# A change to a kernel

A Trainium2 kernel in Tile. Each change is traced through the code before it is run; then its result is given, and at the end why.

## The inputs

From the reference program:

~~~python
D_MODEL = 1024
BATCH = 1
SEQ = 256
DEPTH = 2
HEAD_DIM = 64
Q_BLOCK = 128
GLA_HEADS = 4
GLA_DK = 64
GLA_DV = 128
GLA_GATE_RANK = 16
GLA_GATE_TAU = 16.0
GLA_CHUNK = 64
DSA_HEADS = 8
IDX_HEADS = 8
IDX_DIM = 64
DSA_TOPK_MAX = 256
FOX_HEADS = 8
FORGET_BIAS_MEAN = 2.0
DIL_HEADS = 8
DIL_PATTERNS = ((128, 1), (512, 4), (2048, 16))
REL_BUCKETS = 32
REL_MAX_DIST = 2048
REL_HEADS = 8
D_FF = 2816
N_EXPERTS = 8
TOP_K = 2
D_FF_EXPERT = 3584
ALPHA = (2 * DEPTH) ** 0.25
BETA = (8 * DEPTH) ** -0.25
LN_EPS = 1e-5
AB_SPLITS = (GLA_HEADS * GLA_DK, GLA_HEADS * GLA_DK, GLA_HEADS * GLA_DV, GLA_HEADS * GLA_DV, GLA_GATE_RANK,
             DSA_HEADS * HEAD_DIM, DSA_HEADS * HEAD_DIM, DSA_HEADS * HEAD_DIM,
             IDX_HEADS * IDX_DIM, IDX_DIM, IDX_HEADS)
CD_SPLITS = (FOX_HEADS * HEAD_DIM, FOX_HEADS * HEAD_DIM, FOX_HEADS * HEAD_DIM, FOX_HEADS,
             DIL_HEADS * HEAD_DIM, DIL_HEADS * HEAD_DIM, DIL_HEADS * HEAD_DIM)
W_AB = sum(AB_SPLITS)
def setup_inputs(seed=0):
    out = dict(first_inputs(seed))
    for name, value in second_inputs(seed + 1).items():
        if name != "x":
            out[name + "_2"] = value
    return out
def setup_inputs(seed=0):
    import zlib
    import numpy as np
    out = dict(_drawn_inputs(seed))
    spreads = {}
    factors = {'b_gate_a': 4.054,
     'g_norm_a': 8.0,
     'b_forget': 33.664,
     'mix_norm_g_2': 5.167,
     'conv_b_2': 9.813,
     'conv_ln_g_2': 18.81,
     'conv_ln_b_2': 19.562,
     'ffn_norm_g_2': 3.972,
     'final_norm_g_2': 7.738}
    for name, (base, spread) in spreads.items():
        noise = np.random.default_rng([zlib.crc32(name.encode()), seed]).standard_normal(out[name].shape)
        drawn = base * np.exp(spread * noise) if base else spread * noise
        out[name] = jnp.asarray(drawn.astype(out[name].dtype))
    for name, factor in factors.items():
        out[name] = (out[name] * factor).astype(out[name].dtype)
    return out
~~~

## The kernel

This version passes the check below. Parts that the changes do not touch are left out, as marked.

~~~python
import math
from contextlib import ExitStack
import numpy as np
import concourse.bass as bass
import concourse.tile as tile
from concourse import mybir
from concourse._compat import with_exitstack
F32 = mybir.dt.float32
F32R = mybir.dt.float32r
BF16 = mybir.dt.bfloat16
I32 = mybir.dt.int32
U32 = mybir.dt.uint32
AF = mybir.ActivationFunctionType
ALU = mybir.AluOpType
AX = mybir.AxisListType
P = 128
D = 1024
T = 256
NEG = -1e30
ALPHA = 4.0 ** 0.25
FF = 2816
FFE = 3584
NE = 8
R_RAW = 3
N_SPLIT = 3
AHEAD = 2
NATIVE2 = ()
class Stream:
    def __init__(self, tc, raw_pool, pool, blocks, n_raw=R_RAW, n_split=N_SPLIT, ahead=AHEAD, native=()):
        self.tc, self.nc = tc, tc.nc
        self.raw_slots = [(raw_pool, "wraw")] * n_raw
        self.split_slots = [pool] * n_split
        self.blocks, self.native = blocks, native
        self.base_ahead = ahead
        self.ready, self.raws = [], []
        self.n_raw = self.n_used = 0
        self.more_raw = self.more_split = ([], 0)
        self.first = False
    def more(self, blocks, *pools):
        self.more_raw = ([(p, t) for p, t, n in pools for _ in range(n)], self.n_used + blocks)
    def wider(self, blocks, pool, n):
        self.more_split = ([pool] * n, self.n_used + blocks)
    @staticmethod
    def _slot(base, more, i):
        slots = base + more[0] if i < more[1] else base
        return slots[i % len(slots)]
    def _load(self):
        pool, tag = self._slot(self.raw_slots, self.more_raw, self.n_raw)
        raw = pool.tile([P, 2048], F32, tag=tag, name="wraw")
        for c in self._parts(self.n_raw):
            self.nc.sync.dma_start(raw[:, c], self.blocks[self.n_raw][:, c])
        self.n_raw += 1
        self.raws.append(raw)
    def _parts(self, i):
        return [slice(0, 2048)] if i else [slice(0, 1024), slice(1024, 2048)]
    def _split(self):
        nc = self.nc
        i = self.n_used + len(self.ready)
        raw = self.raws.pop(0)
        if i in self.native:
            self.ready.append((raw, None))
            return
        pool = self._slot(self.split_slots, self.more_split, i)
        wh = pool.tile([P, 2048], F32R, tag="wh", name="wh")
        wl = pool.tile([P, 2048], F32R, tag="wl", name="wl")
        for c in self._parts(i):
            nc.scalar.activation(wh[:, c], raw[:, c], AF.Copy)
            nc.vector.tensor_tensor(wl[:, c], raw[:, c], wh[:, c].bitcast(F32), op=ALU.subtract)
        self.ready.append((wh, wl))
    def take(self):
        if self.first:
            with self.tc.high_priority():
                self._fill()
        else:
            self._fill()
        self.n_used += 1
        return self.ready.pop(0)
    def _fill(self):
        n = len(self.blocks)
        deep = len(self.raw_slots)
        if self.n_used < self.more_raw[1]:
            deep = max(deep, min(deep + len(self.more_raw[0]), self.more_raw[1] - self.n_used))
        while self.n_raw < min(self.n_used + deep, n):
            self._load()
        ahead = self.base_ahead
        if self.n_used < self.more_split[1]:
            ahead += len(self.more_split[0])
        while self.n_used + len(self.ready) < min(self.n_used + 1 + ahead, self.n_raw):
            self._split()
@with_exitstack
def tile_model(ctx, tc, io, out, upto=None):
    nc = tc.nc
    cp = ctx.enter_context(tc.tile_pool(name="cp", bufs=1))
    xp = ctx.enter_context(tc.tile_pool(name="xp", bufs=6))
    rawp = ctx.enter_context(tc.tile_pool(name="rawp", bufs=R_RAW))
    wp = ctx.enter_context(tc.tile_pool(name="wp", bufs=N_SPLIT))
    sp = ctx.enter_context(tc.tile_pool(name="sp", bufs=4))
    ps = ctx.enter_context(tc.tile_pool(name="ps", bufs=1, space=bass.MemoryType.PSUM))
    def ffn_order(w1, w3, w2, n, lag=1):
        r = []
        for j in range(n):
            r += [w1[j], w3[j]]
            if j >= lag:
                r.append(w2[j - lag])
        return r + [w2[j] for j in range(n - lag, n)]
    NF, NM = FF // 256, FFE // 256
# ... lines 107 to 111 left out
    order += moe_order
    second = len(order)
    order += [io["w_in2"][i] for i in range(10)] + [io["w_out2"][i] for i in range(4)]
    order += ffn_order(io["w1_2"], io["w3_2"], io["w2_2"], NF)
    ws = Stream(tc, rawp, wp, order, native=[second + i for i in NATIVE2])
    groups = {"acc": (0, 1, 2, 3), "mm": (4, 5, 6, 7), "lg4": (0, 1, 2, 3), "lg": (2, 3), "ppt": (4, 5), "po": (6,),
              "pj": (7,), "acc0": (0, 1), "acc1": (2, 3)}
    turns = {g: 0 for g in groups}
    def bank(group, name):
        i = groups[group][turns[group] % len(groups[group])]
        turns[group] += 1
        return ps.tile([P, 512], F32, tag="bank%d" % i, name=name)
    def mmt(name="mm"):
        return bank("mm", name)
    def mm(o, l, r, start, stop):
        nc.tensor.matmul(o, l, r, start=start, stop=stop, skip_group_check=True)
    def mm3(o, lh, ll, rh, rl, start, stop):
        mm(o, lh, rh, start, False)
        mm(o, lh, rl, False, False)
        mm(o, ll, rh, False, stop)
    def split_to(oh, ol, src):
        nc.scalar.activation(oh, src, AF.Copy)
        nc.vector.tensor_tensor(ol, src, oh.bitcast(F32), op=ALU.subtract)
    def tok(tt):
        return slice(tt * P, (tt + 1) * P)
    def half(nh):
        return slice(nh * 512, (nh + 1) * 512)
    def load_const(pool, name):
        ap = io[name]
        t = pool.tile(list(ap.shape), F32, tag=name, name=name, bufs=1)
        nc.gpsimd.dma_start(t, ap)
        return t
    def bcast(pool, ap, name):
        t = pool.tile([P, D], F32, tag=name, name=name, bufs=1)
        nc.gpsimd.dma_start(t, ap.partition_broadcast(P))
        return t
    def ln_params(pool, gi):
        return bcast(pool, io["ln_g"][gi], "lng"), bcast(pool, io["ln_b"][gi], "lnb")
    def transpose_tile(src, tt, oh, ol, full=None, group="mm"):
        for kk in range(2):
            pt = bank(group, "ptr")
            for j in range(4):
                k = kk * 4 + j
                nc.tensor.transpose(pt[:, tok(j)], src[:, tok(k)], ident)
            v = pt.rearrange("p (j t) -> p j t", j=4)
            ks = slice(kk * 4, kk * 4 + 4)
            split_to(oh[:, ks, tok(tt)], ol[:, ks, tok(tt)], v)
            if full is not None:
                nc.scalar.activation(full[:, ks, tok(tt)], v, AF.Copy)
    def new_xT():
        h = xp.tile([P, 8, T], F32R, tag="b8", name="xTh")
        l = xp.tile([P, 8, T], F32R, tag="b8", name="xTl")
        return h, l
    def new_oT():
        h = xp.tile([P, 8, T], F32R, tag="b8", name="oTh")
        l = xp.tile([P, 8, T], F32R, tag="b8", name="oTl")
        return h, l
    def take8():
        return [w if w is None else w.rearrange("p (k n) -> p k n", k=8) for w in ws.take()]
    def take2():
        return [w.rearrange("p (k n) -> p k n", k=2) for w in ws.take()]
    def proj_cols(xT, full=None, group="mm"):
        wh, wl = take8()
        o = bank(group, "pc")
        for ct in range(2):
            for k in range(8):
                oc = o[:, ct * 256:(ct + 1) * 256]
                if wl is None:
                    mm(oc, wh[:, k, tok(ct)], full[:, k, :], k == 0, k == 7)
                else:
                    mm3(oc, wh[:, k, tok(ct)], wl[:, k, tok(ct)], xT[0][:, k, :], xT[1][:, k, :], k == 0, k == 7)
        return o.rearrange("p (c t) -> p c t", c=2)
    def proj_tok(xT, n=1, group="mm"):
        w_ = [take8() for _ in range(n)]
        o_ = [bank(group, "pt") for _ in range(n)]
        for tt in range(2):
            for (wh, wl), o in zip(w_, o_):
                for k in range(8):
                    mm3(o[:, tt * 256:(tt + 1) * 256], xT[0][:, k, tok(tt)], xT[1][:, k, tok(tt)],
                        wh[:, k, :], wl[:, k, :], k == 0, k == 7)
        o_ = [o.rearrange("p (c t) -> p c t", c=2) for o in o_]
        return o_ if n > 1 else o_[0]
    def proj_small(xT, w, name):
        o = mmt("psm")
        for k in range(8):
            for i, (a, b) in enumerate(((0, 0), (0, 1), (1, 1), (1, 0))):
                mm(o[:8, :T], w[a][:, k, :], xT[b][:, k, :], k == 0 and i == 0, k == 7 and i == 3)
        s_ = sp.tile([8, T], F32, tag="psm", name="psm", bufs=1)
        nc.vector.tensor_copy(s_, o[:8, :T])
        r = mmt(name)[:, :16].rearrange("p (t h) -> p t h", t=2)
        for tt in range(2):
            nc.tensor.transpose(r[:, tt, :], s_[:, tok(tt)], ident[:8, :8])
        return r
    def out_mms(acc, oT, w, k0, tt, first, last):
        for kk in range(2):
            for nh in range(2):
                mm3(acc[nh], oT[0][:, k0 + kk, tok(tt)], oT[1][:, k0 + kk, tok(tt)],
                    w[0][:, kk, half(nh)], w[1][:, kk, half(nh)], first and kk == 0, last and kk == 1)
    def new_acc(t):
        return [bank("acc%d" % t, "acc%d" % nh) for nh in range(2)]
    def rstd_of(var, eps, scale=1.0, n=1):
        v = sp.tile([P, n], F32, tag="rs_a%d" % n, name="rs_a")
        nc.gpsimd.tensor_scalar(v, var, scale, eps, op0=ALU.mult, op1=ALU.add)
        r = sp.tile([P, n], F32, tag="rs_b%d" % n, name="rs_b")
        nc.gpsimd.tensor_tensor(r, v, mhalf[:, :n], op=ALU.pow)
        return r
    def residual_ln(pool, x, acc, params, xn, tt, xT):
        with tc.high_priority():
            _residual_ln(pool, x, acc, params, xn, tt, xT)
    def _residual_ln(pool, x, acc, params, xn, tt, xT):
        g, b = params
        r = pool.tile([P, D], F32, tag="r", name="r", bufs=2)
        s2 = sp.tile([P, 2], F32, tag="s2", name="s2")
# ... lines 225 to 227 left out
        nmu = sp.tile([P, 1], F32, tag="nmu", name="nmu")
        nc.vector.scalar_tensor_tensor(nmu, s2[:, 0:1], s2[:, 1:2], mrow, op0=ALU.add, op1=ALU.mult)
        ss = sp.tile([P, 1], F32, tag="ss", name="ss")
        nc.scalar.activation(xn[:, tt], r, AF.Square, bias=nmu, scale=1.0, accum_out=ss)
        rs = rstd_of(ss, 1e-5, 1.0 / D)
        for nh in range(2):
            c = half(nh)
            nc.vector.scalar_tensor_tensor(r[:, c], r[:, c], nmu, g[:, c], op0=ALU.add, op1=ALU.mult)
            nc.vector.scalar_tensor_tensor(xn[:, tt, c], r[:, c], rs, b[:, c], op0=ALU.mult, op1=ALU.add)
        transpose_tile(xn[:, tt], tt, *xT, group="acc%d" % tt)
    def rms_tile(pool, h, g, o):
        ss = sp.tile([P, 1], F32, tag="ss", name="ss")
        nc.scalar.activation(o, h, AF.Square, accum_out=ss)
        rs = rstd_of(ss, 1e-6, 1.0 / D)
        nc.vector.scalar_tensor_tensor(o, h, rs, g, op0=ALU.mult, op1=ALU.mult)
    def ffn(fp, fr, fw, xT, n, finish):
        accs = [new_acc(0), new_acc(1)]
        ws.more(3 * n, (fr, "wraw", 4))
        ws.wider(3 * n, fw, 1)
        ws.first = False
        def silu(h1):
            s1 = fp.tile([P, 2, 256], F32, tag="s1", name="s1")
            nc.scalar.activation(s1, h1, AF.Silu)
            return s1
        def gate(s1, h3):
            a = fp.tile([P, 2, 256], F32, tag="a", name="a")
            nc.vector.tensor_tensor(a, s1, h3, op=ALU.mult)
            return a
        def turn(a):
            pt = mmt("pa")
            for ft in range(2):
                for tt in range(2):
                    nc.tensor.transpose(pt[:, tok(ft * 2 + tt)], a[:, tt, tok(ft)], ident)
            ah = fp.tile([P, 2, T], F32R, tag="ah", name="ah")
            al = fp.tile([P, 2, T], F32R, tag="al", name="al")
            split_to(ah, al, pt.rearrange("p (f t) -> p f t", f=2))
            return ah, al
        h1, h3 = proj_tok(xT, 2)
        a = gate(silu(h1), h3)
        for j in range(1, n):
            s1 = silu(proj_tok(xT))
            aT = turn(a)
            a = gate(s1, proj_tok(xT))
            w = take2()
            if j < n - 1:
                for tt in range(2):
                    out_mms(accs[tt], aT, w, 0, tt, j == 1, False)
        w1 = take2()
        out_mms(accs[0], aT, w, 0, 0, False, False)
        aT1 = turn(a)
        out_mms(accs[0], aT1, w1, 0, 0, False, True)
        finish(0, accs[0])
        out_mms(accs[1], aT, w, 0, 1, False, False)
        out_mms(accs[1], aT1, w1, 0, 1, False, True)
        finish(1, accs[1])
    def make_rows(mk, oh, table, which):
        pb = mmt("pb")
        mm(pb[:8, :384], tabs[:, table, :], oh, True, True)
        sb = mk([8, 384], "sb")
        nc.vector.tensor_copy(sb, pb[:8, :384])
        scr = tc.dram_tile([8, 384], F32, name="scr%d" % which)
        nc.gpsimd.dma_start(scr, sb)
        rows = tc.dram_tile([P, 3072], F32, name="rows%d" % which)
        nc.gpsimd.dma_start(rows, scr.rearrange("h m -> (h m)").partition_broadcast(P))
        return rows
    def load_strip(pool, rows):
        st = pool.tile([P, 8, 256], F32, tag="strip", name="strip")
        src = bass.AP(tensor=rows.tensor, offset=rows.offset + 127, ap=[[3071, P], [384, 8], [1, 256]])
        nc.gpsimd.dma_start(st, src)
        return st
    def attention(mk, mkT, qT, kT, v, strip, extra, oT, k0, lg="lg", on_act=False):
        zs = {}
        def scores(tt, q):
            S = P * (tt + 1)
            lgs = [bank(lg, "lg").rearrange("p (i s) -> p i s", i=2) for _ in range(2)]
            for i in range(2):
                hp = 2 * q + i
                for j in range(2):
                    r = slice(j * 64, j * 64 + 64)
                    mm(lgs[j][:, i, :S], qT[r, hp, tok(tt)], kT[r, hp, :S], True, extra is None)
                if extra:
                    for j in range(2):
                        l, r = extra(hp * 2 + j, tt)
                        mm(lgs[j][:, i, :S], l, r, False, True)
            zs[tt, q] = []
            for j in range(2):
                z = mk([P, 2, 256], "z")
                mx = sp.tile([P, 2], F32, tag="mx", name="mx")
                nm = sp.tile([P, 2], F32, tag="nm", name="nm")
                sm = sp.tile([P, 2], F32, tag="sm", name="sm")
                rs = sp.tile([P, 2], F32, tag="rsm", name="rsm")
                for i in range(2):
                    h = (2 * q + i) * 2 + j
                    nc.vector.tensor_tensor_reduce(z[:, i, :S], lgs[j][:, i, :S], strip(h)[:, 256 - S:], 1.0, -3e38,
                                                   op0=ALU.add, op1=ALU.max, accum_out=mx[:, i:i + 1])
                nc.vector.tensor_scalar(nm, mx, -1.0, None, op0=ALU.mult)
                for i in range(2):
                    nc.scalar.activation(z[:, i, :S], z[:, i, :S], AF.Exp, bias=nm[:, i:i + 1], scale=1.0,
                                         accum_out=sm[:, i:i + 1])
                nc.vector.reciprocal(rs, sm)
                for i in range(2):
                    if on_act:
                        nc.scalar.activation(z[:, i, :S], z[:, i, :S], AF.Copy, scale=rs[:, i:i + 1])
                    else:
                        nc.vector.tensor_scalar(z[:, i, :S], z[:, i, :S], rs[:, i:i + 1], None, op0=ALU.mult)
                zs[tt, q].append(z)
        def values(tt, q):
            pTs = []
            for z in zs.pop((tt, q)):
                pt = bank("ppt", "ppt")
                for i in range(2):
                    for st in range(tt + 1):
                        nc.tensor.transpose(pt[:, tok(i * (tt + 1) + st)], z[:, i, tok(st)], ident)
                pT = mkT([P, 4 * P], "pT")
                n = 2 * (tt + 1) * P
                nc.scalar.activation(pT[:, :n], pt[:, :n], AF.Copy)
                pTs.append(pT)
            po = bank("po", "po")[:, :T].rearrange("p (i t) -> p i t", i=2)
            for i in range(2):
                for st in range(tt + 1):
                    for j in range(2):
                        h = (2 * q + i) * 2 + j
                        mm(po[j * 64:(j + 1) * 64, i, :], v[:, st, h * 64:(h + 1) * 64],
                           pTs[j][:, tok(i * (tt + 1) + st)], st == 0, st == tt)
            c = slice(k0 + 2 * q, k0 + 2 * q + 2)
            split_to(oT[0][:, c, tok(tt)], oT[1][:, c, tok(tt)], po)
        return scores, values
    STEPS = ((0, 0), (0, 1), (1, 0), (1, 1))
    class Mix:
        def __init__(self, oT, finish):
            self.oT, self.finish = oT, finish
            self.w, self.acc = [], [None, None]
        def part(self, tt, i):
            if i == 0:
                self.acc[tt] = new_acc(tt)
            if i == len(self.w):
                self.w.append(take2())
            out_mms(self.acc[tt], self.oT, self.w[i], 2 * i, tt, i == 0, i == 3)
            if i == 3:
                self.finish(tt, self.acc[tt])
    def neg_log_sigmoid(mk, o, xin, shape):
        ab, e, u, c = [mk(shape, "ls" + n) for n in ("ab", "e", "u", "c")]
        eng = nc.vector
        nc.scalar.activation(ab, xin, AF.Abs)
        nc.scalar.activation(c, xin, AF.Copy)
        nc.scalar.activation(e, ab, AF.Exp, scale=-1.0)
        eng.tensor_tensor(ab, ab, c, op=ALU.subtract)
        eng.tensor_scalar(u, e, 1.0, None, op0=ALU.add)
        eng.tensor_scalar(c, u, -1.0, None, op0=ALU.add)
        eng.tensor_tensor(e, e, c, op=ALU.subtract)
        nc.scalar.activation(u, u, AF.Ln)
        nc.scalar.activation(c, u, AF.Exp, scale=-1.0)
# ... lines 380 to 383 left out
    def stop(name, t):
        if upto == name:
            for tt in range(2):
                nc.sync.dma_start(out[tok(tt), :], t[:, tt, :])
            return True
        return False
    x = xp.tile([P, 2, D], F32, tag="b8", name="x0")
    ident = cp.tile([P, P], F32, tag="ident", name="ident")
    with tc.high_priority():
        nc.sync.dma_start(x[:, 0], io["x"][0:P, :])
        nc.sync.dma_start(ident, io["c_ident"])
        nc.sync.dma_start(x[:, 1], io["x"][P:2 * P, :])
    mhalf = cp.tile([P, 4], F32, tag="mhalf", name="mhalf")
    nc.gpsimd.memset(mhalf, -0.5)
    mrow = cp.tile([P, 1], F32, tag="mrow", name="mrow")
    nc.gpsimd.memset(mrow, -1.0 / D)
    xT = new_xT()
    for tt in range(2):
# ... lines 402 to 405 left out
    nident = cp.tile([P, P], BF16, tag="nident", name="nident")
    nc.vector.tensor_scalar(nident, ident, NEG, None, op0=ALU.mult)
    with tc.tile_pool(name="l0", bufs=1) as lp:
        def t2(shape, name):
            return lp.tile(shape, F32, tag="t2", name=name, bufs=4)
        oT = new_oT()
        sel = lp.tile([P, 2, 256], BF16, tag="sel", name="sel")
        qT = lp.tile([P, 4, T], F32, tag="qT", name="qT")
        kT = lp.tile([P, 4, T], F32, tag="kT", name="kT")
        vb = lp.tile([P, 2, 512], F32, tag="vb", name="vb")
        with tc.tile_pool(name="gla", bufs=1) as gp:
            def g2(shape, name):
                return gp.tile(shape, F32, tag="g2", name=name, bufs=4)
# ... lines 419 to 421 left out
            gnorm = gp.tile([P, P], F32, tag="gnorm", name="gnorm")
            nc.gpsimd.dma_start(gnorm, io["g_norm"].partition_broadcast(P))
            oh = t2([33, 384], "oh")
            nc.gpsimd.dma_start(oh, io["c_oh"][:, 0, :])
            ws.first = True
            misc = proj_cols(xT)
            kiT = gp.tile([P, T], F32, tag="kiT", name="kiT")
            nc.scalar.activation(kiT, misc[:, 0, :], AF.Copy)
            gw = gp.tile([P, T], F32, tag="gw", name="gw")
            nc.gpsimd.memset(gw[0:32, :], 1.0)
            nc.vector.tensor_copy(gw[0:16, :], misc[0:16, 1, :])
            nc.vector.tensor_copy(gw[32:40, :], misc[32:40, 1, :])
            qiT = gp.tile([P, 4, T], F32, tag="qiT", name="qiT")
# ... lines 435 to 437 left out
            wi = gp.tile([P, 2, 8], F32, tag="wi", name="wi")
# ... lines 439 to 444 left out
            for tt in range(2):
                S = P * (tt + 1)
                sc = gp.tile([P, 256], F32, tag="sc", name="sc", bufs=2)
# ... lines 448 to 463 left out
                for r in range(8):
                    m8 = sp.tile([P, 8], F32, tag="m8", name="m8")
# ... lines 466 to 476 left out
            nc.scalar.activation(qaT, proj_cols(xT), AF.Copy, scale=0.125)
            nc.scalar.activation(kaT, proj_cols(xT), AF.Copy)
            va = gp.tile([P, 2, 512], F32, tag="va", name="va")
            for i in range(2):
                nc.scalar.activation(va[:, :, i * 256:(i + 1) * 256], proj_tok(xT), AF.Copy)
            sg = gp.tile([P, 2, 512], F32, tag="sg", name="sg")
            for i in range(2):
# ... lines 484 to 487 left out
            for tt in range(2):
                QK = gp.tile([P, 2, 7, P], F32, tag="QK", name="QK")
                QX = gp.tile([P, 2, P], F32, tag="QX", name="QX", bufs=2)
                E2 = gp.tile([P, 2, 8, P], F32, tag="E2", name="E2")
                for pr in range(2):
                    gt = g[:, tt, tok(pr)]
                    for hf in range(2):
                        pe = mmt("pe")
                        if hf == 0:
                            mm(pe, gt, cE[:, 0:4, :], True, True)
                        else:
                            mm(pe[:, :384], gt, cE[:, 4:7, :], True, True)
                            mm(pe[:, 384:], gt, cE[:, 7 + tt, :], True, True)
                        nc.scalar.activation(E2[:, pr, hf * 4:(hf + 1) * 4, :], pe.rearrange("p (l t) -> p l t", l=4), AF.Exp)
                for lv in range(7):
# ... lines 503 to 506 left out
                    nc.vector.tensor_tensor(ov[:, :, :, 1, :], ev[:, :, :, 1, :], qv[:, :, :, 1, :], op=ALU.mult)
                nc.vector.tensor_tensor(QX, E2[:, :, 7, :], (kaT if tt == 0 else qaT)[:, :, tok(tt)], op=ALU.mult)
                xl.append(QX)
                at = t2([P, 4, P], "AT")
                nc.gpsimd.memset(at, 0.0)
                for lp2 in range(4):
                    pas = [bank("acc", "pA").rearrange("p (l a t) -> p l a t", l=2, a=2) for _ in range(2)]
                    for l in range(2):
                        lv = lp2 * 2 + l
                        for pr in range(2):
                            for j in range(2):
                                r = slice(j * 64, j * 64 + 64)
                                if lv < 7:
                                    mm(pas[j][:, l, pr, :], QK[r, pr, lv, :], QK[r, pr, lv, :], True, True)
                                else:
                                    mm(pas[j][:, l, pr, :], kaT[r, pr, tok(tt)], qaT[r, pr, tok(tt)], True, True)
                    for j in range(2):
# ... lines 524 to 528 left out
            for i in range(2):
                nc.scalar.activation(qT[:, 2 * i:2 * i + 2, :], proj_cols(xT), AF.Copy, scale=0.125)
            cross = g2([P, 4, P], "cross")
            pxs = [mmt("pX")[:, :T].rearrange("p (a t) -> p a t", a=2) for _ in range(2)]
# ... lines 533 to 538 left out
            for tt in range(2):
# ... lines 540 to 545 left out
                ss = sp.tile([P, 4], F32, tag="ssg", name="ssg")
                o_s = g2([P, 4, P], "o_s")
                sq = g2([P, P], "sq")
                nc.scalar.activation(o_s, po.rearrange("p (h v) -> p h v", h=4), AF.Copy)
                for h in range(4):
                    nc.scalar.activation(sq, o_s[:, h, :], AF.Square, accum_out=ss[:, h:h + 1])
                rs = rstd_of(ss, 1e-5, 1.0 / P, n=4)
                for h in range(4):
                    nc.vector.scalar_tensor_tensor(o_s[:, h, :], o_s[:, h, :], rs[:, h:h + 1], sg[:, tt, tok(h)],
                                                   op0=ALU.mult, op1=ALU.mult)
                pt = mmt("pgt")
                for h in range(4):
                    nc.tensor.transpose(pt[:, tok(h)], o_s[:, h, :], ident)
                split_to(oT[0][:, 0:4, tok(tt)], oT[1][:, 0:4, tok(tt)], pt.rearrange("p (h t) -> p h t", h=4))
            for i in range(2):
                nc.scalar.activation(kT[:, 2 * i:2 * i + 2, :], proj_cols(xT), AF.Copy)
        with tc.tile_pool(name="t0", bufs=1) as tp, tc.tile_pool(name="t0w", bufs=2) as wo:
            lnp = ln_params(tp, 0)
            oh = tp.tile([33, 2, 384], F32, tag="oh", name="oh")
            nc.gpsimd.dma_start(oh, io["c_oh"][:, 1:3, :])
            ws.wider(6, wo, 2)
            xn = xp.tile([P, 2, D], F32, tag="b8", name="xn")
            xT2 = new_xT()
            scores, values = attention(t2, lambda sh, n: tp.tile(sh, F32, tag="r", name=n, bufs=2), qT, kT, vb,
                                       lambda h: strip[:, h, :], lambda h, tt: (nident, sel[:, tt, :P * (tt + 1)]), oT, 4)
            mix = Mix(oT, lambda tt, acc: residual_ln(tp, x, acc, lnp, xn, tt, xT2))
            for i in range(2):
                scores(0, i)
                nc.scalar.activation(vb[:, :, i * 256:(i + 1) * 256], proj_tok(xT, group="pj"), AF.Copy)
            values(0, 0)
            mix.part(0, 0)
# ... lines 577 to 579 left out
            scores(1, 1)
            ws.first = False
            mix.part(0, 2)
            values(1, 0)
# ... lines 584 to 588 left out
            x = xn
            rows += [make_rows(t2, oh[:, i, :], i, i + 1) for i in range(2)]
    if stop("l0mix", x):
        return
    with tc.tile_pool(name="f0", bufs=2) as fp, tc.tile_pool(name="f0r", bufs=4) as fr, tc.tile_pool(name="f0w", bufs=1) as fw:
        lnp = ln_params(fp, 1)
        xn = xp.tile([P, 2, D], F32, tag="b8", name="xn")
# ... lines 596 to 600 left out
    with tc.tile_pool(name="l1", bufs=1) as lp:
        def t2(shape, name):
            return lp.tile(shape, F32, tag="t2", name=name, bufs=6)
        strip = load_strip(lp, rows[1])
        oT = new_oT()
        ws.first = True
        with tc.tile_pool(name="fox", bufs=1) as gp:
            cF = load_const(gp, "c_F")
            bf = gp.tile([P, 8], F32, tag="bf", name="bf")
# ... lines 610 to 612 left out
            wfh = gp.tile([P, 8, 8], F32R, tag="wfh", name="wfh")
            wfl = gp.tile([P, 8, 8], F32R, tag="wfl", name="wfl")
            split_to(wfh, wfl, wfr)
            R16 = gp.tile([16, 256], F32, tag="R16", name="R16")
            L16 = gp.tile([16, 8, 256], F32, tag="L16", name="L16")
            def forget():
                pf = proj_small(xT, (wfh, wfl), "pf")
                fb = gp.tile([P, 2, 8], F32, tag="fb", name="fb")
                nc.vector.tensor_tensor(fb, pf, bf[:, None, :].to_broadcast([P, 2, 8]), op=ALU.add)
                L = gp.tile([P, 2, 2, 16], F32, tag="L", name="L")
                nc.gpsimd.memset(L, 0.0)
                neg_log_sigmoid(lambda sh, n: gp.tile(sh, F32, tag=n, name=n), L[:, :, 0, 0:8], fb, [P, 2, 8])
                nc.vector.tensor_scalar(L[:, :, 1, 8:16], L[:, :, 0, 0:8], -1.0, None, op0=ALU.mult)
                for s, o in ((0, None), (1, None)):
# ... lines 627 to 629 left out
                    if s == 0:
                        nc.vector.tensor_scalar(R16, pF[:16, :256], c16[:, 0:1], None, op0=ALU.add)
                    else:
                        for h in range(8):
                            nc.vector.tensor_scalar(L16[:, h, :], pF[:16, :256], c16[:, 1:2], c16[:, 2 + h:3 + h],
                                                    op0=ALU.add, op1=ALU.mult)
            qT = gp.tile([P, 4, T], F32, tag="qT", name="qT")
            kT = gp.tile([P, 4, T], F32, tag="kT", name="kT")
            v = gp.tile([P, 2, 512], F32, tag="v", name="v")
            qT2 = lp.tile([P, 4, T], F32, tag="qT", name="qT2")
            kT2 = lp.tile([P, 4, T], F32, tag="kT", name="kT2")
            v2 = lp.tile([P, 2, 512], F32, tag="v", name="v2")
            def cols(t, i, scale, group="mm"):
                nc.scalar.activation(t[:, 2 * i:2 * i + 2, :], proj_cols(xT, group=group), AF.Copy, scale=scale)
            for i, o in enumerate(proj_tok(xT, 2)):
                nc.scalar.activation(v[:, :, i * 256:(i + 1) * 256], o, AF.Copy)
            for i, o in enumerate(proj_tok(xT, 2)):
                nc.scalar.activation(v2[:, :, i * 256:(i + 1) * 256], o, AF.Copy)
            forget()
            for i in range(2):
# ... lines 650 to 661 left out
            values(*STEPS[3])
        with tc.tile_pool(name="t1", bufs=1) as tp, tc.tile_pool(name="t1w", bufs=2) as wo:
            lnp = ln_params(tp, 2)
            ws.wider(4, wo, 2)
            xn = xp.tile([P, 2, D], F32, tag="b8", name="xn")
            xT = new_xT()
            scores, values = attention(t2, t2, qT2, kT2, v2, lambda h: strip[:, h, :], None, oT, 4)
            mix = Mix(oT, lambda tt, acc: residual_ln(tp, x, acc, lnp, xn, tt, xT))
            scores(0, 0)
            mix.part(0, 0)
            scores(0, 1)
            values(0, 0)
            mix.part(0, 1)
            scores(1, 0)
            values(0, 1)
            ws.first = False
            mix.part(0, 2)
            scores(1, 1)
            values(1, 0)
# ... lines 681 to 687 left out
    with tc.tile_pool(name="moe", bufs=1) as mp, tc.tile_pool(name="moe2", bufs=2) as m2, ExitStack() as mctx:
# ... lines 689 to 691 left out
        wrh = mp.tile([P, 8, 8], F32R, tag="wrh", name="wrh")
        wrl = mp.tile([P, 8, 8], F32R, tag="wrl", name="wrl")
        split_to(wrh, wrl, wrr)
        pr = proj_small(xT, (wrh, wrl), "pr")
        lgt = mp.tile([P, 2, 8], F32, tag="lgt", name="lgt")
        sel = mp.tile([P, 2, 8], F32, tag="msel", name="msel")
        comb = mp.tile([P, 2, 8], F32, tag="comb", name="comb")
        for tt in range(2):
            nc.vector.tensor_copy(lgt[:, tt, :], pr[:, tt, :])
            m8 = sp.tile([P, 8], F32, tag="m8", name="m8")
            nc.vector.max(m8, lgt[:, tt, :])
            t8 = sp.tile([P, 8], F32, tag="t8", name="t8")
            nc.gpsimd.memset(t8, 3e38)
            nc.vector.tensor_copy(t8[:, 0:2], m8[:, 0:2])
            wk = sp.tile([P, 8], F32, tag="wk", name="wk")
            nc.vector.match_replace(wk, t8, lgt[:, tt, :], -3e38)
            nc.vector.tensor_scalar(sel[:, tt, :], wk, -3e38, None, op0=ALU.is_equal)
            nm = sp.tile([P, 1], F32, tag="nm1", name="nm1")
            nc.vector.tensor_scalar(nm, m8[:, 0:1], -1.0, None, op0=ALU.mult)
            ex = sp.tile([P, 8], F32, tag="ex8", name="ex8")
            nc.scalar.activation(ex, lgt[:, tt, :], AF.Exp, bias=nm, scale=1.0)
            dn = sp.tile([P, 1], F32, tag="dn", name="dn")
            nc.vector.tensor_tensor(ex, ex, sel[:, tt, :], op=ALU.mult)
            nc.vector.tensor_reduce(dn, ex, axis=AX.X, op=ALU.add)
            rd = sp.tile([P, 1], F32, tag="rd", name="rd")
# ... lines 717 to 721 left out
        mm(pq[:, 1, :], tri[:, 1, :], sel[:, 0, :], False, True)
        pos = mp.tile([P, 2, 8], F32, tag="pos", name="pos")
        off = mp.tile([P, 2, 8], F32, tag="off", name="off")
        nc.vector.tensor_scalar(off, sel, -1e4, 1e4, op0=ALU.mult, op1=ALU.add)
        nc.vector.tensor_tensor(pos, pq, off, op=ALU.add)
        xh = xp.tile([P, 2, D], F32R, tag="b8", name="xh")
        xl_ = xp.tile([P, 2, D], F32R, tag="b8", name="xl")
        y = xp.tile([P, 2, D], F32, tag="b8", name="y")
        for tt in range(2):
            split_to(xh[:, tt], xl_[:, tt], x[:, tt])
            nc.scalar.activation(y[:, tt], x[:, tt], AF.Copy, scale=ALPHA)
        def gather(e, base):
            Pm = m2.tile([P, 2, P], F32R, tag="Pm", name="Pm")
            for tt in range(2):
                nc.vector.tensor_scalar(Pm[:, tt, :], iota[:, base:base + P], pos[:, tt, e:e + 1], None, op0=ALU.is_equal)
            xg = m2.tile([P, D], F32, tag="xg", name="xg", bufs=1)
            for nh in range(2):
                pgx = mmt("pgx")
                for tt in range(2):
                    mm(pgx, Pm[:, tt, :], xh[:, tt, half(nh)], tt == 0, False)
                    mm(pgx, Pm[:, tt, :], xl_[:, tt, half(nh)], False, tt == 1)
                nc.scalar.activation(xg[:, half(nh)], pgx, AF.Copy)
            eT = (m2.tile([P, 8, P], F32R, tag="eTh", name="eTh"), m2.tile([P, 8, P], F32R, tag="eTl", name="eTl"))
            for kk in range(2):
                pgt = mmt("pgt")
                for j in range(4):
                    nc.tensor.transpose(pgt[:, tok(j)], xg[:, tok(kk * 4 + j)], ident)
                ks = slice(kk * 4, kk * 4 + 4)
                split_to(eT[0][:, ks, :], eT[1][:, ks, :], pgt.rearrange("p (j t) -> p j t", j=4))
            ppt = mmt("ppm")
            for tt in range(2):
                nc.tensor.transpose(ppt[:, tok(tt)], Pm.bitcast(F32)[:, tt, :], ident)
            PT = m2.tile([P, 2, P], F32R, tag="PT", name="PT")
            nc.vector.tensor_copy(PT, ppt[:, :T].rearrange("p (t s) -> p t s", t=2))
            return eT, PT
        def scatter(e, PT, acc):
            oh_ = m2.tile([P, 2, 512], F32R, tag="oeh", name="oeh", bufs=1)
            ol_ = m2.tile([P, 2, 512], F32R, tag="oel", name="oel", bufs=1)
            for nh in range(2):
                split_to(oh_[:, nh], ol_[:, nh], acc[nh])
            for tt in range(2):
                for nh in range(2):
                    py = mmt("py")
                    mm(py, PT[:, tt, :], oh_[:, nh], True, False)
                    mm(py, PT[:, tt, :], ol_[:, nh], False, True)
                    nc.vector.scalar_tensor_tensor(y[:, tt, half(nh)], py, comb[:, tt, e:e + 1], y[:, tt, half(nh)],
                                                   op0=ALU.mult, op1=ALU.add)
        def experts(st, base):
            eTs, accs_ = {0: gather(0, base)}, {}
            def down(e, j, aT):
                if j == 0:
                    accs_[e] = new_acc(e % 2)
                wh, wl = [w.rearrange("p (k n) -> p k n", k=2) for w in st.take()]
                for kk in range(2):
                    for nh in range(2):
                        mm3(accs_[e][nh], aT[0][:, kk, :], aT[1][:, kk, :], wh[:, kk, half(nh)], wl[:, kk, half(nh)],
                            j == 0 and kk == 0, j == NM - 1 and kk == 1)
                if j == NM - 1:
                    with tc.high_priority():
                        scatter(e, eTs.pop(e)[1], accs_.pop(e))
            def turn(a):
                pt = mmt("mpt")
                for ft in range(2):
                    nc.tensor.transpose(pt[:, tok(ft)], a[:, tok(ft)], ident)
                ah = m2.tile([P, 2, P], F32R, tag="mah", name="mah")
                al = m2.tile([P, 2, P], F32R, tag="mal", name="mal")
                split_to(ah, al, pt[:, :256].rearrange("p (f t) -> p f t", f=2))
                return ah, al
            gated, turned = None, None
            for e in range(NE):
                for j in range(NM):
                    eT, _ = eTs[e]
                    hh = mmt("hh")
                    nxt = None
                    for w in range(2):
                        wh, wl = [w_.rearrange("p (k n) -> p k n", k=8) for w_ in st.take()]
                        for k in range(8):
                            mm3(hh[:, w * 256:(w + 1) * 256], eT[0][:, k, :], eT[1][:, k, :], wh[:, k, :], wl[:, k, :],
                                k == 0, k == 7)
                        if w == 0 and gated is not None:
                            nxt = (gated[0], gated[1], turn(gated[2]))
                    s1 = m2.tile([P, 256], F32, tag="ms1", name="ms1")
                    nc.scalar.activation(s1, hh[:, :256], AF.Silu)
                    a = m2.tile([P, 256], F32, tag="ma", name="ma")
                    nc.vector.tensor_tensor(a, s1, hh[:, 256:], op=ALU.mult)
                    if turned is not None:
                        down(*turned)
                    if j == NM - 4 and e + 1 < NE:
                        eTs[e + 1] = gather(e + 1, base)
                    gated, turned = (e, j, a), nxt
            nxt = (gated[0], gated[1], turn(gated[2]))
            down(*turned)
            down(*nxt)
        pc = mmt("pcnt")[:, :8]
        mm(pc, tri[:, 1, :], sel[:, 0, :], True, False)
        mm(pc, tri[:, 1, :], sel[:, 1, :], False, True)
        cnt = mp.tile([P, 1], F32, tag="cnt", name="cnt")
        nc.vector.tensor_reduce(cnt, pc, axis=AX.X, op=ALU.max)
        cnti = mp.tile([P, 1], I32, tag="cnti", name="cnti")
        nc.vector.tensor_copy(cnti, cnt)
        with tc.tile_pool(name="moer", bufs=4) as mr:
            ws.first = False
            ws.more(3 * NE * NM, (mr, "wraw", 4), (xp, "b8", 3))
            experts(ws, 0)
        lnpool = mctx.enter_context(tc.tile_pool(name="lnm", bufs=1))
        lnp = ln_params(lnpool, 3)
        mixg = bcast(lnpool, io["mix_g"], "mixg")
        rv = nc.values_load(cnti[0:1, 0:1], min_val=0, max_val=256)
        with tc.If(rv > P):
            with tc.tile_pool(name="over", bufs=1) as op:
                experts(Stream(tc, op, op, moe_order, 1, 1, 0), P)
        x = xp.tile([P, 2, D], F32, tag="b8", name="x4")
        xT = new_xT()
        xTf = xp.tile([P, 8, T], F32, tag="b8", name="xTf") if NATIVE2 else None
        g, b = lnp
        with tc.tile_pool(name="rms1", bufs=2) as tp:
            with tc.high_priority():
                for tt in range(2):
                    st = sp.tile([P, 2, 6], F32, tag="bnst", name="bnst")
                    for nh in range(2):
                        nc.vector.bn_stats(st[:, nh, :], y[:, tt, half(nh)])
                    mv = sp.tile([P, 2], F32, tag="bnmv", name="bnmv")
                    nc.vector.bn_aggr(mv, st)
                    rs = rstd_of(mv[:, 1:2], 1e-5)
                    nc.vector.scalar_tensor_tensor(y[:, tt], y[:, tt], mv[:, 0:1], g, op0=ALU.subtract, op1=ALU.mult)
                    nc.vector.scalar_tensor_tensor(x[:, tt], y[:, tt], rs, b, op0=ALU.mult, op1=ALU.add)
                    if upto != "l1":
                        u = tp.tile([P, D], F32, tag="u", name="u")
                        rms_tile(tp, x[:, tt], mixg, u)
                        transpose_tile(u, tt, *xT, full=xTf)
    if stop("l1", x):
        return
    with tc.tile_pool(name="s1", bufs=1) as lp:
        def t2(shape, name):
            return lp.tile(shape, F32, tag="t2", name=name, bufs=6)
        cw = load_const(lp, "conv_w")
        cpar = load_const(lp, "conv_p")
        strip = load_strip(lp, rows[2])
        c512 = lp.tile([P, P], F32, tag="c512", name="c512")
        nc.gpsimd.memset(c512, 1.0 / 512.0)
        ones = lp.tile([P, P], F32, tag="ones", name="ones")
        nc.gpsimd.memset(ones, 1.0)
        oT = new_oT()
        ug = lp.tile([P, 4, 30 + T], F32, tag="ug", name="ug")
        nc.gpsimd.memset(ug[:, :, 0:30], 0.0)
        ga = lp.tile([P, 4, T], F32, tag="ga", name="ga")
        cv = lp.tile([P, 4, T], F32, tag="cv", name="cv")
        ws.first = True
        for ct in range(4):
            o = proj_cols(xT, xTf)
            nc.scalar.activation(ga[:, ct, :], o[:, 0, :], AF.Sigmoid)
            nc.vector.tensor_tensor(ug[:, ct, 30:], ga[:, ct, :], o[:, 1, :], op=ALU.mult)
        qT = lp.tile([P, 4, T], F32, tag="qT", name="qT")
        kT = lp.tile([P, 4, T], F32, tag="kT", name="kT")
        for i in range(2):
            nc.scalar.activation(qT[:, 2 * i:2 * i + 2, :], proj_cols(xT, xTf), AF.Copy, scale=0.125)
        for i in range(2):
            nc.scalar.activation(kT[:, 2 * i:2 * i + 2, :], proj_cols(xT, xTf), AF.Copy)
        v = lp.tile([P, 2, 512], F32, tag="v", name="v")
        scores, values = attention(t2, t2, qT, kT, v, lambda h: strip[:, h, :], None, oT, 0, on_act=True)
        def conv(ct):
            nc.scalar.activation(cv[:, ct, :], ug[:, ct, 0:T], AF.Identity, bias=cpar[:, 0, ct:ct + 1], scale=cw[:, ct, 0:1])
            for j in range(1, 31):
                nc.vector.scalar_tensor_tensor(cv[:, ct, :], ug[:, ct, j:j + T], cw[:, ct, j:j + 1], cv[:, ct, :],
                                               op0=ALU.mult, op1=ALU.add)
        for i, step in enumerate(STEPS):
            conv(i)
            scores(*step)
            if i < 2:
                nc.scalar.activation(v[:, :, i * 256:(i + 1) * 256], proj_tok(xT, group="pj"), AF.Copy)
            if i:
                values(*STEPS[i - 1])
        with tc.tile_pool(name="t2", bufs=1) as tp, tc.tile_pool(name="t2w", bufs=1) as wo:
            ffng = bcast(tp, io["ffn_g"], "ffng")
            ws.wider(4, wo, 1)
            xn = xp.tile([P, 2, D], F32, tag="b8", name="h1")
            xT = new_xT()
            def finish(tt, acc):
                for nh in range(2):
                    nc.vector.tensor_tensor(xn[:, tt, half(nh)], x[:, tt, half(nh)], acc[nh], op=ALU.add)
                u = tp.tile([P, D], F32, tag="u", name="u", bufs=2)
                rms_tile(tp, xn[:, tt], ffng, u)
                transpose_tile(u, tt, *xT, group="acc%d" % tt)
            mix = Mix(oT, finish)
            pmu = bank("pj", "pmu")
            for ct in range(4):
                mm(pmu[:, :T], c512, cv[:, ct, :], ct == 0, ct == 3)
            nc.vector.tensor_tensor(cv, cv, pmu[:, None, :T].to_broadcast([P, 4, T]), op=ALU.subtract)
            nc.scalar.activation(ga, cv, AF.Square)
            values(*STEPS[3])
# ... lines 912 to 916 left out
            vr = sp.tile([P, 2], F32, tag="vr", name="vr")
            nc.vector.tensor_copy(vr, pvr[:, 0:2])
            rs = rstd_of(vr, 1e-5, n=2)
            mix.part(0, 1)
            dg = lp.tile([P, 2, P], F32, tag="dg", name="dg")
            prs = bank("pj", "prs")
            for tt in range(2):
                nc.vector.tensor_scalar(dg[:, tt, :], ident, rs[:, tt:tt + 1], None, op0=ALU.mult)
                mm(prs[:, tok(tt)], ones, dg[:, tt, :], True, True)
            nc.vector.tensor_tensor(cv, cv, prs[:, None, :T].to_broadcast([P, 4, T]), op=ALU.mult)
            for ct in range(4):
                nc.scalar.activation(cv[:, ct, :], cv[:, ct, :], AF.Silu, bias=cpar[:, 2, ct:ct + 1],
                                     scale=cpar[:, 1, ct:ct + 1])
                split_to(oT[0][:, 4 + ct, :], oT[1][:, 4 + ct, :], cv[:, ct, :])
            ws.first = False
            for part in ((1, 0), (1, 1), (0, 2), (0, 3), (1, 2), (1, 3)):
                mix.part(*part)
# ... lines 934 to 936 left out
    with tc.tile_pool(name="f2", bufs=2) as fp, tc.tile_pool(name="f2r", bufs=4) as fr, tc.tile_pool(name="f2w", bufs=1) as fw:
        fing = bcast(fp, io["fin_g"], "fing")
        def last(tt, acc):
            r = fp.tile([P, D], F32, tag="r", name="r")
            for nh in range(2):
                nc.vector.tensor_tensor(r[:, half(nh)], x[:, tt, half(nh)], acc[nh], op=ALU.add)
            o = fp.tile([P, D], F32, tag="o", name="o", bufs=1)
            rms_tile(fp, r, fing, o)
            nc.sync.dma_start(out[tok(tt), :], o)
        ffn(fp, fr, fw, xT, NF, last)
def _buckets(max_dist, dist):
    f = np.float32
    d = np.maximum(dist, 1).astype(f)
    large = 16 + (np.log(d / f(16)) / f(math.log(max_dist / 16)) * f(16)).astype(np.int32)
    large = np.minimum(large, 31)
    return np.where(dist < 16, np.maximum(dist, 0), large)
def _constants():
# ... lines 954 to 960 left out
    E = np.zeros((P, 9, P), f)
    M = np.zeros((P, 8, P), f)
# ... lines 963 to 984 left out
    F = np.zeros((P, 384), f)
# ... lines 986 to 1001 left out
def _kn(w):
    n = w.shape[1] // 256
    return np.ascontiguousarray(w.reshape(8, P, n, 256).transpose(2, 1, 0, 3)).reshape(n, P, 2048)
def _k2(w):
    n = w.shape[0] // 256
    return np.ascontiguousarray(w.reshape(n, 2, P, 1024).transpose(0, 2, 1, 3)).reshape(n, P, 2048)
# ... lines 1008 to 1050 left out
def build(arrays, upto=None):
    import concourse.bacc as _bacc
    nc = _bacc.Bacc("TRN2", target_bir_lowering=False, num_devices=1)
    io = {n: nc.dram_tensor("in_" + n + "_dram", a.shape, mybir.dt.from_np(a.dtype), kind="ExternalInput").ap()
          for n, a in arrays.items()}
    out = nc.dram_tensor("out_0_dram", (T, D), F32, kind="ExternalOutput").ap()
    with tile.TileContext(nc) as tc:
        tile_model(tc, io, out, upto)
    return nc
def kernel(**inputs):
    from concourse.bass_utils import run_bass_kernel_spmd as _run
    arrays = _layout(inputs)
    nc = build(arrays)
    r = _run(nc, [{"in_" + n + "_dram": a for n, a in arrays.items()}], core_ids=[0])
    return r.results[0]["out_0_dram"].reshape(1, T, D)
~~~

## The check

Each version is built for the chip and then run in the instruction-level simulator with its race detector on. The run must end, and the outputs must be finite and agree with the reference within bounds. A version can fail by a data race, a semaphore race, a deadlock, NaN or inf, wrong values, a read of memory that it has not written, or a refusal by the build. The simulator fills memory that was never written with NaN and refuses most reads of bytes that still belong to an earlier tile. Tile gives a tile its slot at its first write; tiles of one tag take their slots in the order in which the code first writes them, while other ready work may be reordered; a deadlock over slots is found when the kernel is built. The race detector takes semaphore waits and drains, with what follows from them, as order. Queue order serves between TensorE's matmuls and transposes, except in the row-tile case below; on another engine it does not order a compute instruction's write after an earlier compute instruction's read, whatever the distance. It also counts as data races, when nothing orders them, two engines on one PSUM bank and 32-partition quadrant, reads included; two matmuls from different row tiles of one tiling mode into one bank and quadrant; and two Pool instructions in which different Q7 cores both read or both write the same 16 partitions, the cores being counted from each operand's start partition. A wait on an engine's compute instruction covers its earlier compute instructions. Most reads of SBUF or PSUM bytes last written under another tensor's name are refused, padding included.

## Change 1, to the kernel above

~~~diff
--- before.py
+++ after.py
@@ -24,7 +24,7 @@
 R_RAW = 3
 N_SPLIT = 3
 AHEAD = 2
-NATIVE2 = ()
+NATIVE2 = (0,4,5,6,7)
 class Stream:
     def __init__(self, tc, raw_pool, pool, blocks, n_raw=R_RAW, n_split=N_SPLIT, ahead=AHEAD, native=()):
         self.tc, self.nc = tc, tc.nc
@@ -36,6 +36,8 @@
         self.n_raw = self.n_used = 0
         self.more_raw = self.more_split = ([], 0)
         self.first = False
+        self.limit = len(blocks)
+        self.after = []
     def more(self, blocks, *pools):
         self.more_raw = ([(p, t) for p, t, n in pools for _ in range(n)], self.n_used + blocks)
     def wider(self, blocks, pool, n):
@@ -63,10 +65,21 @@
         pool = self._slot(self.split_slots, self.more_split, i)
         wh = pool.tile([P, 2048], F32R, tag="wh", name="wh")
         wl = pool.tile([P, 2048], F32R, tag="wl", name="wl")
-        for c in self._parts(i):
-            nc.scalar.activation(wh[:, c], raw[:, c], AF.Copy)
-            nc.vector.tensor_tensor(wl[:, c], raw[:, c], wh[:, c].bitcast(F32), op=ALU.subtract)
+        with ExitStack() as queued:
+            for ins in self.after:
+                queued.enter_context(self.tc.issue_after(ins.ins))
+            for c in self._parts(i):
+                nc.scalar.activation(wh[:, c], raw[:, c], AF.Copy)
+                nc.vector.tensor_tensor(wl[:, c], raw[:, c], wh[:, c].bitcast(F32), op=ALU.subtract)
         self.ready.append((wh, wl))
+    def hold(self, n=0):
+        self.limit = self.n_used + n
+    def resume(self, after=(), n=None):
+        self.after = after
+        if n is not None:
+            self.hold(n)
+            self._fill()
+        self.limit = self.n_used + n if n is not None else len(self.blocks)
     def take(self):
         if self.first:
             with self.tc.high_priority():
@@ -85,7 +98,7 @@
         ahead = self.base_ahead
         if self.n_used < self.more_split[1]:
             ahead += len(self.more_split[0])
-        while self.n_used + len(self.ready) < min(self.n_used + 1 + ahead, self.n_raw):
+        while self.n_used + len(self.ready) < min(self.n_used + 1 + ahead, self.n_raw, self.limit):
             self._split()
 @with_exitstack
 def tile_model(ctx, tc, io, out, upto=None):
@@ -131,7 +144,7 @@
         mm(o, ll, rh, False, stop)
     def split_to(oh, ol, src):
         nc.scalar.activation(oh, src, AF.Copy)
-        nc.vector.tensor_tensor(ol, src, oh.bitcast(F32), op=ALU.subtract)
+        return nc.vector.tensor_tensor(ol, src, oh.bitcast(F32), op=ALU.subtract)
     def tok(tt):
         return slice(tt * P, (tt + 1) * P)
     def half(nh):
@@ -239,7 +252,7 @@
         ss = sp.tile([P, 1], F32, tag="ss", name="ss")
         nc.scalar.activation(o, h, AF.Square, accum_out=ss)
         rs = rstd_of(ss, 1e-6, 1.0 / D)
-        nc.vector.scalar_tensor_tensor(o, h, rs, g, op0=ALU.mult, op1=ALU.mult)
+        return nc.vector.scalar_tensor_tensor(o, h, rs, g, op0=ALU.mult, op1=ALU.mult)
     def ffn(fp, fr, fw, xT, n, finish):
         accs = [new_acc(0), new_acc(1)]
         ws.more(3 * n, (fr, "wraw", 4))
@@ -668,6 +681,7 @@
             scores, values = attention(t2, t2, qT2, kT2, v2, lambda h: strip[:, h, :], None, oT, 4)
             mix = Mix(oT, lambda tt, acc: residual_ln(tp, x, acc, lnp, xn, tt, xT))
             scores(0, 0)
+            ws.hold(4)
             mix.part(0, 0)
             scores(0, 1)
             values(0, 0)
@@ -728,8 +742,9 @@
         xl_ = xp.tile([P, 2, D], F32R, tag="b8", name="xl")
         y = xp.tile([P, 2, D], F32, tag="b8", name="y")
         for tt in range(2):
-            split_to(xh[:, tt], xl_[:, tt], x[:, tt])
+            done = split_to(xh[:, tt], xl_[:, tt], x[:, tt])
             nc.scalar.activation(y[:, tt], x[:, tt], AF.Copy, scale=ALPHA)
+        ws.resume([done], 1)
         def gather(e, base):
             Pm = m2.tile([P, 2, P], F32R, tag="Pm", name="Pm")
             for tt in range(2):
@@ -822,6 +837,8 @@
         with tc.tile_pool(name="moer", bufs=4) as mr:
             ws.first = False
             ws.more(3 * NE * NM, (mr, "wraw", 4), (xp, "b8", 3))
+            ws.resume()
+            ws.limit = second
             experts(ws, 0)
         lnpool = mctx.enter_context(tc.tile_pool(name="lnm", bufs=1))
         lnp = ln_params(lnpool, 3)
@@ -847,7 +864,10 @@
                     nc.vector.scalar_tensor_tensor(x[:, tt], y[:, tt], rs, b, op0=ALU.mult, op1=ALU.add)
                     if upto != "l1":
                         u = tp.tile([P, D], F32, tag="u", name="u")
-                        rms_tile(tp, x[:, tt], mixg, u)
+                        done = rms_tile(tp, x[:, tt], mixg, u)
+                    if tt == 1:
+                        ws.resume([done])
+                        ws._fill()
                         transpose_tile(u, tt, *xT, full=xTf)
     if stop("l1", x):
         return
~~~

### Trace

1. The hunks in order.
 - `NATIVE2 = (0,4,5,6,7)`: five blocks of `w_in2` are kept as raw F32; `xTf` (tag "b8") now exists.
 - `Stream.__init__`: `limit` and `after` are new.
 - `_split`: the split's two instructions are traced inside `issue_after(ins.ins)` contexts; `hold` and `resume` are new.
 - `_fill`: the split loop is also bounded by `self.limit`.
 - `split_to` and `rms_tile` return their last VectorE instruction.
 - Layer 1 mix: `ws.hold(4)` after `scores(0, 0)`.
 - MoE: `done = split_to(...)`, then `ws.resume([done], 1)`; before `experts`, `ws.resume()` and `ws.limit = second`.
 - rms1 loop: `done = rms_tile(...)`, then a new `if tt == 1:` holding `ws.resume([done])`, `ws._fill()` and the `transpose_tile` line.

2. Native blocks. Does a `(raw, None)` pair reach only code that accepts it? `take8` passes None through, and `proj_cols` tests `wl is None`. `w_in2` has 10 blocks: `proj_cols(xT, xTf)` takes 0 to 3 for the conv, 4 and 5 for q, 6 and 7 for k; `proj_tok` takes 8 and 9. Natives 0, 4, 5, 6, 7 all land in `proj_cols`. Both matmul operands there are F32 in SBUF and the output is one PSUM bank's half, [128, 256]. Legal, and the start flag stands at k == 0.

3. Raw slots under natives. A native raw stays live until its matmuls. With `n_used = m`, `_fill` loads up to block m+2, which needs one of the three rawp slots; at the latest it can take that of block m-1, whose matmuls were written before this take. For m = second+6, blocks 6, 7 and 8 are held and block 5 is consumed. No slot cycle.

4. `hold(4)`. At that point `limit = n_used + 4`. `Mix.part` calls `take2` for i = 0 to 3, exactly four takes. On the fourth, `n_used` is limit-1 and the bound still permits that block, so `ready.pop(0)` finds a pair. After it, `n_used == limit` and no MoE block is split unless it already was; up to three raws sit in rawp, and nothing else needs those slots until MoE takes resume.

5. `resume([done], 1)`. `hold(1)` gives limit = n_used+1, `_fill` splits at most one MoE block, then the limit is set again to the same value. The edge is a NoSync one on `done`'s engine, VectorE, so the first block's subtract is queued behind the xh/xl subtraction. `done` depends on `x` and `xh`, neither of which waits on that split. No cycle arises.

6. `ws.resume()` followed by `ws.limit = second`. `after` becomes empty; splits may go up to block second-1. For the last expert take, `n_used = second-1`: the bound is min(second+2, n_raw, second), so the block itself is available. Loads go on to second+1 at that take; index `i < more_raw[1]` is false for them, so they use rawp rather than xp. Are the three "b8" raws freed before x4? All have index below `second`, and all are split by `experts`; yes.

7. The overflow branch. It builds its own `Stream`, whose `limit` is `len(moe_order)` and whose `after` is empty, so it is untouched by the new state. The main stream holds only raw loads in rawp across it.

8. "b8" count with `xTf`. In rms1 the live tiles are y, x4, xTh, xTl, xTf: five of six. In s1: x4, xTh, xTl, xTf, oTh, oTl: six. For t2, h1 and the new xT come after block 9's `proj_tok`, the last reader of the old xT; x4, oTh, oTl, h1 and two new make six. Fits.

9. The rms1 loop by hand. The text now reads: `if upto != "l1":` with `u = tp.tile(...)` and `done = rms_tile(...)`; then, at the same indent, `if tt == 1:` with `ws.resume([done])`, `ws._fill()` and `transpose_tile(u, tt, *xT, full=xTf)`.
 - tt = 0: x[:, 0] and u are written; the `if` is false, so no transpose.
 - tt = 1: u is written, the fill runs, and `transpose_tile(u, 1, ...)` writes `oh[:, ks, tok(1)]`, `ol[:, ks, tok(1)]` and `full[:, ks, tok(1)]`, that is columns 128 to 255.
 Is there another writer of columns 0 to 127 of this xTh, xTl or xTf? `xT = new_xT()` and `xTf` are created just above the loop, and the printed code up to the s1 projections writes them only through this call. None.

10. The fill inside tt == 1. `n_used = second`; blocks second to second+2 are raw; block 0 is passed native, blocks 1 and 2 take two of three wp pairs, freed by the experts' matmuls. Their subtracts are queued behind `done`, which depends on nothing of theirs. Build passes this point.

11. The first read of the unwritten half. In s1, ct = 0 takes native block 0: `mm(oc, wh[:, k, tok(ct)], full[:, k, :], ...)` reads `xTf[:, k, 0:256]`, including columns 0 to 127. For k = 0 those 512 bytes per partition were never written under the name xTf; xTf's "b8" slot was used before, by the raws or by earlier "b8" tiles. The simulator refuses this read of bytes last written under another tensor's name. Blocks 1 to 3 would read xTh and xTl the same way. No later instruction fills these columns before the matmul.

12. Could something fail earlier? The only earlier candidates are slot cycles (steps 3, 5, 8, 10), which close, and the new edges, which only order VectorE work behind an earlier VectorE instruction. No added instruction touches PSUM outside Tile's tracking. The lines left out (part of `_layout` and the loop around the MoE weights) do not write xTf between its creation and s1.

13. Weighing. The missing transpose of the first token tile is certain on every schedule: half of xTf, xTh and xTl stays unwritten, and the first projection of the second stage reads it. The expected first failure is a refused read of bytes belonging to an earlier tile; NaN or wrong values would only follow if that read were allowed. Forecast: a read of memory not written by this tile.

Verdict before the run: it reads memory that it has not written, or goes out of bounds (chance of passing: 2 in 100).

### Result

The version read memory that it had not written, or went out of bounds.

~~~text
RuntimeError: Attempt to read data for sbuf tensor xTh_26317 (id: 3617) accessed memory that's potentially conflicting with
  - wraw_15295 (line 51, id: 2047)
~~~

## Trying a fix

Steps 9 and 11 found this: `transpose_tile` stands under `if tt == 1:`, so columns 0 to 127 of `xTh_26317` are unwritten. Their bytes still belong to `wraw_15295`, made by `_load` at line 51 in an expert's "b8" slot. Both token tiles need the transpose; only the resume belongs to the second.

~~~diff
--- before.py
+++ after.py
@@ -866,7 +866,7 @@
                         u = tp.tile([P, D], F32, tag="u", name="u")
                         done = rms_tile(tp, x[:, tt], mixg, u)
-                    if tt == 1:
-                        ws.resume([done])
-                        ws._fill()
+                        if tt == 1:
+                            ws.resume([done])
+                            ws._fill()
                         transpose_tile(u, tt, *xT, full=xTf)
     if stop("l1", x):
~~~

Each token tile now fills its own 128 columns of `xTh`, `xTl` and `xTf`, so no projection reads an earlier tile's bytes. The resume and the fill keep their place before the second transpose, and the "b8" count stays at six or fewer. The new risk is what the early failure hid: the native F32 blocks, and splits queued behind `done`, which first run now in the later stages. The slot and edge arguments of steps 3, 8 and 10 hold, so a pass is likely. Chance of passing: 91 in 100.

The patched version passed the check.

The run confirms that moving the call out of the `if` is enough: both halves are now written, and the fault is cured rather than hidden. The native blocks, `hold`, `resume` and the queued splits all stay, and no order is added beyond the change's own. They passed together, so none is proven alone. The patched version was not run on a chip. The printed code shows no other place to mend.

## Why change 1 failed

The rule that decides comes from the check's text: most reads of SBUF or PSUM bytes last written under another tensor's name are refused, as the read of `xTh` was here. Before the change, `transpose_tile` stood in the `if upto != "l1":` body and ran for both values of `tt`, so every column had a writer before the projections. On a chip, by the code, stale bytes would stand in for the first 128 tokens' activations: wrong results (not run).

The trace in hindsight. Steps 9 and 11 decided it. Step 11 is false in one place: "The first read of the unwritten half" was put at `xTf` by native block 0, but the message names `xTh`, which step 11 gave only to blocks 1 to 3. A likely reason is that `xTf` is copied after `split_to` on each half, so work on `xTh` was ready sooner; the runs do not show it. Step 12 describes the left-out lines too narrowly, since marked gaps also stand in `_residual_ln`, the layers and `_constants`; none lies between the creation of `xTf` and the s1 projections, so its conclusion stands. The patched version was built and passed, which settles the slot-cycle doubts of steps 3, 5, 8 and 10 and the use of the native blocks in step 2.

To carry over. When lines are inserted before a call inside a per-tile loop, check by indentation that the call still runs on every trip, and that each half of its destination has a writer before a full-width read.
